# A change to a kernel

A Trainium2 kernel in Tile. Each change is traced through the code before it is run; then its result is given, and at the end why.

## The inputs

From the reference program:

~~~python
D_MODEL = 1024
BATCH = 1
SEQ = 512
DEPTH = 1
DEC_BATCH = 1
DEC_SEQ = 64
PAST_LEN = 512
CHUNK = 64
HEAD_DIM = 64
N_HEADS = D_MODEL // HEAD_DIM
RWKV_W = N_HEADS * HEAD_DIM
LORA_W = 64
LORA_A = 64
LORA_G = 128
SHIFT_W = 3 * RWKV_W + LORA_W + LORA_A + LORA_G
GMLP_W = D_MODEL
GMLP_CHUNK = 128
GMLP_GC = 128
GMLP_GROUPS = GMLP_W // GMLP_GC
IN_W = SHIFT_W + 2 * GMLP_W + 2 * D_MODEL
D_FF = -(-8 * D_MODEL // (3 * 256)) * 256
RMS_EPS = 1e-6
GN_EPS = 64e-5
LN_EPS = 1e-5
kernel_name = "rwkv7_gmlp_griffin_merge_stream_step"
_drawn_inputs = setup_inputs
def setup_inputs(seed: int = 0) -> dict:
    key = jax.random.key(seed)
    ks = jax.random.split(key, 32)
    nrm = lambda k, shape, s: jax.random.normal(k, shape, jnp.float32) * s
    L = DEPTH
    return {
        "x_prompt": nrm(ks[0], (BATCH, SEQ, D_MODEL), 1.0),
        "x_sample": nrm(ks[1], (DEC_BATCH, DEC_SEQ, D_MODEL), 1.0),
        "state_shift": nrm(ks[2], (L, DEC_BATCH, 1, SHIFT_W), 1.0),
        "state_wkv": nrm(ks[3], (L, DEC_BATCH, N_HEADS, HEAD_DIM, HEAD_DIM), 0.1),
        "g_pre_mix": 1.0 + nrm(ks[4], (L, D_MODEL), 0.05),
        "w_in": nrm(ks[5], (L, D_MODEL, IN_W), D_MODEL ** -0.5),
        "mu_shift": jax.random.uniform(ks[6], (L, SHIFT_W), jnp.float32),
        "w0": jax.random.uniform(ks[7], (L, RWKV_W), jnp.float32, -4.0, -0.5),
        "w_lora_w": nrm(ks[8], (L, LORA_W, RWKV_W), 0.5 * LORA_W ** -0.5),
        "a0": nrm(ks[9], (L, RWKV_W), 0.1),
        "w_lora_a": nrm(ks[10], (L, LORA_A, RWKV_W), 0.5 * LORA_A ** -0.5),
        "w_lora_g": nrm(ks[11], (L, LORA_G, RWKV_W), LORA_G ** -0.5),
        "k_k": 0.85 + nrm(ks[12], (L, RWKV_W), 0.05),
        "k_a": 1.0 + nrm(ks[13], (L, RWKV_W), 0.05),
        "r_k": nrm(ks[14], (L, N_HEADS, HEAD_DIM), 0.1),
        "gn_g": 1.0 + nrm(ks[15], (L, RWKV_W), 0.05),
        "gn_b": nrm(ks[16], (L, RWKV_W), 0.01),
        "ln_v_g": 1.0 + nrm(ks[17], (L, GMLP_W), 0.05),
        "ln_v_b": nrm(ks[18], (L, GMLP_W), 0.01),
        "w_spatial": nrm(ks[19], (L, GMLP_GROUPS, GMLP_CHUNK, GMLP_CHUNK), GMLP_CHUNK ** -0.5),
        "b_spatial": 1.0 + nrm(ks[20], (L, GMLP_GROUPS, GMLP_CHUNK), 0.05),
        "w_proj_a": nrm(ks[21], (L, RWKV_W, D_MODEL), RWKV_W ** -0.5),
        "w_proj_b": nrm(ks[22], (L, GMLP_W, D_MODEL), GMLP_W ** -0.5),
        "w_o": nrm(ks[23], (L, D_MODEL, D_MODEL), D_MODEL ** -0.5),
        "g_post_mix": 1.0 + nrm(ks[24], (L, D_MODEL), 0.05),
        "g_pre_ffn": 1.0 + nrm(ks[25], (L, D_MODEL), 0.05),
        "w_gate": nrm(ks[26], (L, D_MODEL, D_FF), D_MODEL ** -0.5),
        "w_up": nrm(ks[27], (L, D_MODEL, D_FF), D_MODEL ** -0.5),
        "w_down": nrm(ks[28], (L, D_FF, D_MODEL), D_FF ** -0.5),
        "g_post_ffn": 1.0 + nrm(ks[29], (L, D_MODEL), 0.05),
    }
def setup_inputs(seed=0):
    import zlib
    import numpy as np
    out = dict(_drawn_inputs(seed))
    spreads = {}
    factors = {'gn_g': 3.276, 'gn_b': 27.933, 'ln_v_b': 5.817, 'b_spatial': 2.839}
    for name, (base, spread) in spreads.items():
        noise = np.random.default_rng([zlib.crc32(name.encode()), seed]).standard_normal(out[name].shape)
        drawn = base * np.exp(spread * noise) if base else spread * noise
        out[name] = __import__('jax').numpy.asarray(drawn.astype(out[name].dtype))
    for name, factor in factors.items():
        out[name] = (out[name] * factor).astype(out[name].dtype)
    return out
~~~

## The kernel

This version passes the check below. Parts that the changes do not touch are left out, as marked.

~~~python
import numpy as np
import concourse.bass as bass
from concourse import mybir
F32 = mybir.dt.float32
F32R = mybir.dt.float32r
ACT = mybir.ActivationFunctionType
ALU = mybir.AluOpType
AX = mybir.AxisListType
PSUM = bass.MemoryType.PSUM
P = 128
D = 1024
TS = 64
TP = 512
T = TS + TP
HALF = T // 2
NH = 16
HD = 64
NPAIR = NH // 2
NCH = T // 64
SHIFT_W = 3328
D_FF = 2816
NFF = D_FF // P
KD = D // P
RMS_EPS = 1e-6
GN_EPS = 64e-5
LN_EPS = 1e-5
CDEC = float(np.exp(-0.5))
WB = 3
# ... lines 29 to 37 stand in the diff
ZOFF = 448
BLK_R, BLK_K, BLK_V, BLK_DW, BLK_DG = 0, 8, 16, 24, 25
BLK_U, BLK_GV, BLK_GA, BLK_GB = 26, 34, 42, 50
VEC = {}
# ... lines 42 to 84 left out
    lo = np.stack([np.concatenate([ww, ww]), np.concatenate([wa, wa]), wg])
# ... lines 86 to 91 left out
OUTS = {
# ... lines 93 to 101 left out
    st = lambda v: np.asarray(v).reshape(NH, HD, HD).transpose(0, 2, 1)[None, None]
# ... lines 103 to 107 left out
class Weave:
    def __init__(self):
        self.now = 0.0
        self.events = {}
        self.items, self.queue, self.cur = [], [], None
    def signal(self, *ev):
        self.events[ev] = self.now
    def ready(self, w):
        if isinstance(w, tuple):
            ev, lat = w
            return self.events[ev] + lat if ev in self.events else None
        return w
# ... lines 120 to 143 left out
    def run(self, *streams):
        waits = {s: 0.0 for s in streams}
        while waits if streams else True:
            go, first = None, None
            for s in waits:
                t = self.ready(waits[s])
                if t is not None and t <= self.now:
                    go = s
                    break
                if t is not None:
                    first = t if first is None else min(first, t)
            if go is not None:
                try:
                    w = next(go)
                    waits[go] = w if isinstance(w, tuple) else self.now + w
                except StopIteration:
                    del waits[go]
                continue
            if self.cur is None:
                self.cur = self.begin()
            if self.cur is not None:
                try:
                    if not next(self.cur):
                        continue
                except StopIteration:
                    self.cur = None
                    continue
            if first is None:
                assert not streams, "no stream can go on"
                return
            self.now = first
def layer(tc, I, O):
    from contextlib import ExitStack
    nc = tc.nc
    pe, dve, act, pool, sp = nc.tensor, nc.vector, nc.scalar, nc.gpsimd, nc.sync
    f = lambda t: t.bitcast(F32)
    def mk(name, **kw):
        es = ExitStack()
        return es, es.enter_context(tc.tile_pool(name=name, bufs=1, **kw))
    ps_es, psum = mk("ps", space=PSUM)
    nb = {"d": 2, "a": 2}
    c_es, cp = mk("const")
    w_es, wp = mk("weights")
    cst = cp.tile([P, NCST], F32, name="cst")
    vec = cp.tile([P, NVEC], F32, name="vec")
    ident = cst[:, C_ID:C_ID + P]
    bones = cst[:, C_ONES:C_ONES + P]
    mask = cst[:, C_MASK:C_MASK + P]
    tril = cst[:, C_TRIL:C_TRIL + P]
    x0 = cst[0:3 * NU, C_X0:C_X0 + 11 * 32]
    one = cst[:, C_ONE:C_ONE + 1]
    V = lambda n, j=0: vec[:, VEC[n] + j:VEC[n] + j + 1]
    VS = lambda n, k: vec[:, VEC[n]:VEC[n] + k]
    ps2 = lambda name: psum.tile([P, 1024], F32, tag="d", bufs=nb["d"], name=name)
    ps1 = lambda name: psum.tile([P, 512], F32, tag="a", bufs=nb["a"], name=name)
    ps1c = lambda name, tag="pc": psum.tile([P, 512], F32, tag=tag, bufs=1, name=name)
    flat = lambda ps: ps[:, OFF:OFF + T]
    zflat = lambda ps: ps[:, ZOFF:ZOFF + T]
    HS = (slice(0, HALF), slice(HALF, T))
    HALVES = ((OFF, OFF + HALF, 0, HALF), (512, 512 + HALF, HALF, T))
    clk = Weave()
    def mmul(out, lhsT, rhs, **kw):
        n = 1
        for d in rhs.shape[1:]:
            n *= d
        clk.now += n * (1 if rhs.dtype == F32R else 4) / 2400
        return pe.matmul(out, lhsT, rhs, **kw)
    def mtrans(out, in_, idn):
        clk.now += in_.shape[0] * 4 / 2400
        return pe.transpose(out, in_, idn)
    def wraw(src):
# ... lines 215 to 224 stand in the diff
            c1 = min(c0 + 512, cols)
            keep(pool.tensor_tensor(lo[:, c0:c1], raw[:, c0:c1], f(hi[:, c0:c1]), ALU.subtract))
        return hi, lo
    def wload(src):
# ... lines 229 to 234 stand in the diff
        for n, (w, x) in enumerate(((hi, xh), (hi, xl), (lo, xh))):
            for h in halves:
                o0, o1, t0, t1 = HALVES[h]
                dst = ps[:, o0:o1] if outs is None else outs[h]
                mmul(dst, w[:, ws], x[k][:, t0:t1], start=k == 0 and n == 0, stop=k == kts - 1 and n == 2)
    def dense(ps, wsrc, xh, xl, kts=KD):
        for k0 in range(0, kts, KD):
            wb = wload(wsrc[:, k0 * P:min(k0 + KD, kts) * P])
# ... lines 243 to 250 stand in the diff
        else:
            act.activation(hi, src, ACT.Copy, scale=scale)
            dve.scalar_tensor_tensor(lo, src, scale, f(hi), ALU.mult, ALU.subtract)
        return hi, lo
    GRP = [(0, 64)] + [(64 + 128 * n, 128) for n in range(4)]
    def rstd_cols(out, m, sq, starts, s=None):
# ... lines 257 to 263 stand in the diff
    dve.memset(chalf, 0.5)
    mhalf = cp.tile([P, 10], F32, name="mhalf")
    dve.memset(mhalf, -0.5)
    d_ga = tc.dram_tile([8, P, T], F32, name="d_ga")
    d_gb = tc.dram_tile([8, P, T], F32, name="d_gb")
    d_u = tc.dram_tile([8, P, T], F32, name="d_u")
    d_oa = tc.dram_tile([8, P, T], F32, name="d_oa")
# ... lines 271 to 276 stand in the diff
        def body(ws):
            ps = ps2("pj")
            for k in range(KD):
                for h in range(2):
# ... lines 281 to 286 left out
    def shift_block(name, base, p_):
        def done(ps):
            EV[p_][name] = shifted(base + p_, name, ps=ps)
            clk.signal(name, p_)
        after = ("elem", p_ - 1) if p_ > 0 else None
# ... lines 292 to 298 stand in the diff
                act.activation(st, flat(ps), ACT.Copy)
            sp.dma_start(dst[j], st)
        return project(base + j, done, need)
    def gv_quarter(qd):
        def body(ws):
            for j, (t0, n) in enumerate(GRP):
                dst = ps2("gv")[0:n, 0:256]
                for k in range(KD):
                    hi, lo = ws[k // 4]
                    wsl = slice((k % 4) * 256, (k % 4) * 256 + 256)
# ... lines 309 to 319 stand in the diff
            if p_ > 0 or nm == "v":
                clk.items.append(shift_block(nm, b, p_))
        for _ in range(FILL[p_]):
            clk.items.append(spill(*fillers.pop(0)))
    clk.items += [gv_quarter(qd) for qd in range(4)]
    clk.items += [spill(*x_, need=("chain", NPAIR - 1)) for x_ in fillers]
    def shifted(blk, tag, pieces=None, ps=None, tp=None):
# ... lines 327 to 332 left out
        else:
            src = o
            for ps, hs in pieces:
                dve.tensor_tensor(o[:, hs], ps, rs0[:, hs], ALU.mult)
            act.activation(shc[:, blk, :], o[:, TS - 1:T:T - TS], ACT.Copy)
        act.activation(q[:, 1:T + 1], src, ACT.Copy, scale=V("mu", blk))
        act.activation(q[:, 0:TS + 1:TS], first[:, blk, :], ACT.Copy)
        with tc.high_priority(HPO):
# ... lines 341 to 347 stand in the diff
    x, uh, ul, wf = [], [], [], []
    for k in range(KD):
        t = xp.tile([P, T], F32, name=f"x{k}")
# ... lines 351 to 356 left out
    first = cp.tile([P, 26, 2], F32, name="first")
# ... lines 358 to 389 left out
    with tc.manual_schedule(engines={mybir.EngineType.PE}):
        rb = ps2("rb")
# ... lines 392 to 403 left out
        for k in range(1, KD):
            mm(pk, wf[2], uh, ul, k, KD)
        kr = []
        for ps in (pk, None):
# ... lines 408 to 414 stand in the diff
    xw = shifted(BLK_DW, "r", list(zip(pf[0], HS)), tp=xp)
    tw = xp.tile([P, T], F32, tag="v", name="tw")
    act.activation(tw[0:64], xw[0:64], ACT.Tanh)
# ... lines 418 to 425 left out
    act.activation(tg, xg, ACT.Tanh, scale=0.5)
    dve.tensor_scalar(tg, tg, 0.5, 0.5, ALU.mult, ALU.add)
    dgh, dgl = split(lp, tg, "dg")
    hh, hl = [], []
    for k in range(KD):
        t = xp.tile([P, T], F32, tag="xsq", bufs=4, name="xn")
        dve.scalar_tensor_tensor(t, x[k], V("g_pre_mix", k), rs0, ALU.mult, ALU.mult)
        a, b = split(hp, t, f"h{k}")
# ... lines 434 to 439 stand in the diff
    def lora_raw(hp_):
        raw = lp.tile([P, 3 * P], F32, tag="lraw", bufs=1, name="lraw")
        sp.dma_start(raw, I["w_lora"][hp_].rearrange("p a b -> p (a b)"))
        return raw
    def lora_w(raw, pin=True):
        parts = []
        keep = tc.keep_in_program_order if pin else lambda ins: ins
# ... lines 447 to 453 left out
    def elementwise(E):
        hp_ = E["hp"]
# ... lines 456 to 461 left out
        for dst, w0, own, xx, b0 in ((sgf, 0, slice(0, 64), dwr, 0), (ta, 128, slice(64, 128), dar, 8)):
# ... lines 463 to 468 left out
        act.activation(sgf, sgf, ACT.Identity, scale=0.5, bias=chalf)
# ... lines 470 to 476 left out
        act.activation(EN, L, ACT.Exp, scale=CDEC)
# ... lines 478 to 482 left out
        act.activation(q2, k, ACT.Square, scale=V("k_k", hp_))
        aq = ep.tile([P, T], F32, tag="aq", name="aq")
        act.activation(aq, ta, ACT.Identity, scale=nkk[:, hp_:hp_ + 1], bias=nkk[:, hp_:hp_ + 1])
        act.activation(ta, ta, ACT.Identity, scale=hka[:, hp_:hp_ + 1], bias=omka[:, hp_:hp_ + 1])
# ... lines 487 to 491 left out
        for j, (t0, _) in enumerate(GRP):
# ... lines 493 to 513 left out
        r3 = r.rearrange("p (c t) -> p c t", t=64)
# ... lines 515 to 564 left out
        SV = rp.tile([P, NCH, 2, HD], F32, tag="SV", bufs=2, name="SV")
# ... lines 566 to 577 left out
        for h in range(2):
            rows = slice(64 - 64 * h, 128 - 64 * h)
            act.activation(ZV[rows, :, h, :], SV[rows, :, h, :], ACT.Copy)
            rows = slice(64 * h, 64 * h + 64)
            act.activation(SV[rows, 0, h, :], s0[rows, hp_, :], ACT.Copy)
# ... lines 583 to 589 stand in the diff
            mmul(sb[:, 0:HALF], bones, rk[:, hs], start=True, stop=True)
            dve.tensor_tensor(bonus[:, hs], sb[:, 0:HALF], v[:, hs], ALU.mult)
            yield LAT["bo"]
# ... lines 593 to 596 left out
    def inverse(E):
# ... lines 598 to 605 left out
        with tc.high_priority(UPR):
            tmp = rp.tile([n, 96], F32, tag="Xt", name="Xt")
            for s in range(0, 31):
                w, r = 31 - s, s // 3 + 1
                t3 = tmp[:, 0:r * w].rearrange("u (j t) -> u j t", t=w)
                ins = dve.tensor_tensor(t3, X[:, 0:r, s:s + 1].broadcast_to([n, r, w]), M[:, s:s + 1, s + 1:32].broadcast_to([n, r, w]), ALU.mult)
# ... lines 612 to 642 left out
        for h in range(2):
            a0 = 64 * h
            src = pp[a0:a0 + 32, 0:NCH * 32].rearrange("p (c t) -> p c t", t=32)
            act.activation(AB[a0:a0 + 32, :, 32:64], src, ACT.Copy)
# ... lines 647 to 653 stand in the diff
        for c in range(NCH + 1):
            if c < NCH:
                pc = ps1c("pc")
# ... lines 657 to 681 left out
            for h in range(2):
                dst = Sf[HR[h], 0 if c == 0 else 1, :] if c in (0, NCH - 1) else SV[HR[h], c + 1, h, :]
# ... lines 684 to 686 left out
            yield LAT["S"]
        E["Y"] = Y
        clk.signal("chain", hp_)
# ... lines 690 to 707 stand in the diff
            dve.tensor_tensor(yn[0:64, 0, h, :], y[rows, 0, :], mb[rows, 0].broadcast_to([64, HD]), ALU.mult)
            for par in range(2):
# ... lines 710 to 716 stand in the diff
                t0, n = GRP[j]
                mtrans(pt[:, t0 - c0:t0 - c0 + n], yn[0:n, j].rearrange("p h v -> p (h v)"), ident[0:n, 0:n])
            act.activation(o[:, c0:c1], pt[:, 0:c1 - c0], ACT.Identity, scale=V("gn_g", hp_), bias=V("gn_b", hp_))
            yield LAT["to1"]
        dve.tensor_tensor(o, o, E["bonus"], ALU.add)
        yield LAT["g"]
        for hs in HS:
            ps = ps1("g")
            for n, (w, xx) in enumerate(((lh, dgh), (lh, dgl), (ll, dgh))):
                mmul(ps[:, 0:HALF], w, xx[:, hs], start=n == 0, stop=n == 2)
            dve.tensor_tensor(o[:, hs], o[:, hs], ps[:, 0:HALF], ALU.mult)
# ... lines 728 to 733 stand in the diff
                yield (("elem", p_ - 1), 0.0)
# ... lines 735 to 743 stand in the diff
            yield from inverse(EV[p_])
    def chain_all():
        for p_ in range(NPAIR):
            yield (("inv", p_), LAT["ch0"])
            yield (("elem", p_), LAT["ch1"])
            yield from chain(EV[p_])
    def fin_all():
# ... lines 751 to 974 stand in the diff
def kernel(**inputs):
    import concourse.bacc as bacc
    import concourse.tile as tile
# ... lines 978 to 980 left out
    I = {k[3:]: nc.dram_tensor(k, v.shape, mybir.dt.from_np(v.dtype), kind="ExternalInput").ap() for k, v in arrays.items()}
    O = {k: nc.dram_tensor(f"out_{k}", s, F32, kind="ExternalOutput").ap() for k, s in OUTS.items()}
# ... lines 983 to 986 left out
~~~

## The check

Each version is built for the chip and then run in the instruction-level simulator with its race detector on. The run must end, and the outputs must be finite and agree with the reference within bounds. A version can fail by a data race, a semaphore race, a deadlock, NaN or inf, wrong values, a read of memory that it has not written, or a refusal by the build. The simulator fills memory that was never written with NaN and refuses most reads of bytes that still belong to an earlier tile. Tile gives a tile its slot at its first write; tiles of one tag take their slots in the order in which the code first writes them, while other ready work may be reordered; a deadlock over slots is found when the kernel is built. The race detector takes semaphore waits and drains, with what follows from them, as order. Queue order serves between TensorE's matmuls and transposes, except in the row-tile case below; on another engine it does not order a compute instruction's write after an earlier compute instruction's read, whatever the distance. It also counts as data races, when nothing orders them, two engines on one PSUM bank and 32-partition quadrant, reads included; two matmuls from different row tiles of one tiling mode into one bank and quadrant; and two Pool instructions in which different Q7 cores both read or both write the same 16 partitions, the cores being counted from each operand's start partition. A wait on an engine's compute instruction covers its earlier compute instructions. Most reads of SBUF or PSUM bytes last written under another tensor's name are refused, padding included.

## Change 1, to the kernel above

~~~diff
--- before.py
+++ after.py
@@ -29,9 +29,11 @@
 HPO = 3000
 TCKW = dict(schedule_with_timeline_sim=True)
 UPR = 0
-FILL = (3, 3, 3, 3, 3, 3, 3, 1)
+OAE = (0, 0, 0, 0, 0, 0, 0, 0)
+FILL = (3, 3, 3, 3, 3, 3, 2, 0)
 LAT = {
     "z0": 5.0, "z": 1.3, "n2": 4.0, "rnb": 2.5, "am0": 3.0, "am": 0.6, "tb0": 3.0, "tb": 0.6, "tv0": 2.5, "tv": 0.6, "bo0": 1.5, "bo": 0.6,
+    "ln": 1.5, "oa": 4.5, "oaj": 0.8, "z1": 1.0, "zz": 2.9, "rs": 1.5, "rb": 2.6, "f": 1.0, "f0": 2.0, "sq": 0.45,
     "M": 7.0, "U": 27.0, "mp": 1.8, "mu": 1.5, "ch0": 1.5, "ch1": 1.5, "W": 0.9, "Z": 0.9, "S": 0.9, "gn1": 2.7, "gn2": 3.2, "to": 2.7, "to1": 0.6, "g": 1.5,
 }
 OFF = 224
@@ -215,10 +217,9 @@
         raw = wp.tile([P, KD * P], F32, tag="raw", bufs=2, name="raw")
         sp.dma_start(raw[:, :src.shape[1]], src)
         return raw, src.shape[1]
-    def wsplit(rawc, pin=False):
+    def wsplit(rawc, pin=False, own=None):
         raw, cols = rawc
-        hi = wp.tile([P, KD * P], F32R, tag="whi", bufs=WB, name="whi")
-        lo = wp.tile([P, KD * P], F32R, tag="wlo", bufs=WB, name="wlo")
+        hi, lo = own or [wp.tile([P, KD * P], F32R, tag=tag, bufs=WB, name=tag) for tag in ("whi", "wlo")]
         keep = tc.keep_in_program_order if pin else lambda ins: ins
         keep(act.activation(hi[:, :cols], raw[:, :cols], ACT.Copy))
         for c0 in range(0, cols, 512):
@@ -229,6 +230,20 @@
         return wsplit(wraw(src))
     def wblock(wsrc, kts=KD):
         return [wload(wsrc[:, k * P:min(k + KD, kts) * P]) for k in range(0, kts, KD)]
+    def ahead(todo):
+        raws, done = [], {}
+        def load():
+            if todo:
+                key, src, own = todo.pop(0)
+                raws.append((key, wraw(src), own))
+        def split_next(n=1):
+            for _ in range(n):
+                if raws:
+                    key, raw, own = raws.pop(0)
+                    done.setdefault(key, []).append(wsplit(raw, pin=True, own=own and own()))
+                    load()
+        load()
+        return done, load, split_next
     def mm(ps, wb, xh, xl, k, kts, halves=(0, 1), outs=None):
         hi, lo = wb[k // KD]
         ws = slice((k % KD) * P, (k % KD + 1) * P)
@@ -243,8 +258,8 @@
             for k in range(k0, min(k0 + KD, kts)):
                 mm(ps, {k0 // KD: wb}, xh, xl, k, kts)
     def split(p, src, name, scale=None, eng=dve):
-        hi = p.tile([P, T], F32R, name=name + "h")
-        lo = p.tile([P, T], F32R, name=name + "l")
+        hi = p.tile([P, T], F32R, tag=name + "h", bufs=1, name=name + "h")
+        lo = p.tile([P, T], F32R, tag=name + "l", bufs=1, name=name + "l")
         if scale is None:
             act.activation(hi, src, ACT.Copy)
             eng.tensor_tensor(lo, src, f(hi), ALU.subtract)
@@ -257,7 +272,8 @@
         s = ps1("rs") if s is None else s
         n = len(starts)
         for j, t0 in enumerate(starts):
-            pe.matmul(s[:, j:j + 1], sq[:, t0:t0 + P], one, start=True, stop=True)
+            mmul(s[:, j:j + 1], sq[:, t0:t0 + P], one, start=True, stop=True)
+            clk.now += 0.1
         dve.tensor_scalar(m[:, 0:n], s[:, 0:n], 1.0 / D, RMS_EPS, ALU.mult, ALU.add)
         pool.tensor_tensor(out[:, 0:n], m[:, 0:n], mhalf[:, 0:n], ALU.pow)
     chalf = cp.tile([P, 1], F32, name="chalf")
@@ -271,6 +287,10 @@
     d_x1 = tc.dram_tile([8, P, T], F32, name="d_x1")
     d_inv = [tc.dram_tile([2, 2, NCH, 2, 32, 32], F32, name=f"d_inv{g}") for g in range(NPAIR)]
     EV = [{"hp": p_} for p_ in range(NPAIR)]
+    R = {}
+    def until(*ev):
+        while ev not in clk.events:
+            yield True
     def item(need, srcs, body):
         return (need, lambda: [wraw(src) for src in srcs], lambda raws: [wsplit(r, pin=True) for r in raws], body)
     def project(blk, done, need=None, after=None):
@@ -292,7 +312,7 @@
         return project(base + p_, done, need=("A", p_ - 1) if p_ > 0 else None, after=after)
     def spill(base, j, dst, need=None):
         def done(ps):
-            st = lp.tile([P, T], F32, tag="st", bufs=2, name="st")
+            st = wp.tile([P, T], F32, tag="st", bufs=2, name="st")
             if base != BLK_U:
                 act.activation(st, flat(ps), ACT.Tanh, scale=0.5)
             else:
@@ -309,11 +329,10 @@
                     for i, (xx, w) in enumerate(((hh, hi), (hl, hi), (hh, lo))):
                         mmul(dst, xx[k][:, t0:t0 + n], w[:, wsl], start=k == 0 and i == 0, stop=k == KD - 1 and i == 2)
                     yield
-                while ("vn",) not in clk.events:
-                    yield True
-                act.activation(late["vn"][0:n, j, qd * 256:(qd + 1) * 256], dst, ACT.Copy)
+                yield from until("vn")
+                act.activation(R["vn"][j][0:n, qd * 256:(qd + 1) * 256], dst, ACT.Copy)
+            clk.signal("gv", qd)
         return item(("A", NPAIR - 1), [I["w_gv"][qd, i] for i in range(2)], body)
-    late = {}
     fillers = [(b, j, dst) for b, dst in ((BLK_GA, d_ga), (BLK_GB, d_gb), (BLK_U, d_u)) for j in range(8)]
     for p_ in range(NPAIR):
         for nm, b in (("k", BLK_K), ("r", BLK_R), ("v", BLK_V)):
@@ -341,7 +360,7 @@
             dve.scalar_tensor_tensor(o, src, omm[:, blk:blk + 1], q[:, 0:T], ALU.mult, ALU.add)
         return o
     h_es, hp = mk("hpool", side="right")
-    l_es, lp = mk("lora")
+    l_es, lp = mk("lora", side="right")
     x_es, xp = mk("xpool")
     act.dma_start(vec, I["vec"])
     act.dma_start(cst, I["cst"])
@@ -408,7 +427,7 @@
             if ps is None:
                 ps = ps2("pr")
                 dense(ps, I["w_in"][BLK_R], uh, ul)
-            st = lp.tile([P, T], F32, tag="st", bufs=2, name="st")
+            st = wp.tile([P, T], F32, tag="st", bufs=2, name="st")
             act.activation(st, flat(ps), ACT.Copy)
             kr.append(st)
     clk.prepare()
@@ -434,6 +453,7 @@
         hh.append(a)
         hl.append(b)
     x_es.close()
+    r2_es, rp2 = mk("rwkv2", side="right")
     r_es, rp = mk("rwkv", side="right")
     e_es, ep = mk("elem")
     CG = ((0, 4), (4, 8), (8, 9))
@@ -583,7 +603,7 @@
             pool.memset(SV[rows, 1, h, :], 0.0)
         rk = q2
         dve.scalar_tensor_tensor(rk, r, V("r_k", hp_), km, ALU.mult, ALU.mult)
-        bonus = rp.tile([P, T], F32, tag="bonus", bufs=2, name="bonus")
+        bonus = rp2.tile([P, T], F32, tag="bonus", bufs=2, name="bonus")
         yield LAT["bo0"]
         for hs in HS:
             sb = ps1("bo")
@@ -647,7 +667,7 @@
         clk.signal("inv", E["hp"])
     def chain(E):
         AR, AB, BKt, SV, ZV, eC, hp_ = (E[n] for n in ("AR", "AB", "BKt", "SV", "ZV", "eC", "hp"))
-        Y = rp.tile([P, NCH, HD], F32, tag="Y", bufs=2, name="Y")
+        Y = rp2.tile([P, NCH, HD], F32, tag="Y", bufs=2, name="Y")
         Sf = rp.tile([P, 2, HD], F32, tag="Sf", name="Sf")
         HR = (slice(0, 64), slice(64, 128))
         py = None
@@ -690,18 +710,18 @@
     def finish(E):
         hp_, y = E["hp"], E["Y"]
         lh, ll = E["lg"]
-        m = rp.tile([P, NCH], F32, tag="gm", name="gm")
+        m = rp2.tile([P, NCH], F32, tag="gm", name="gm")
         dve.tensor_reduce(m, y, AX.X, ALU.add)
         dve.tensor_scalar(m, m, 1.0 / HD, None, ALU.mult)
         dve.tensor_tensor(y, y, m.unsqueeze(2).broadcast_to([P, NCH, HD]), ALU.subtract)
-        q = rp.tile([P, NCH, HD], F32, tag="gq", name="gq")
+        q = rp2.tile([P, NCH, HD], F32, tag="gq", name="gq")
         act.activation(q, y, ACT.Square)
         yield LAT["gn1"]
         dve.tensor_reduce(m, q, AX.X, ALU.add)
         dve.tensor_scalar(m, m, 1.0 / HD, GN_EPS, ALU.mult, ALU.add)
         pool.tensor_tensor(m, m, mhalf[:, 0:NCH], ALU.pow)
         yield LAT["gn2"]
-        yn = rp.tile([P, 5, 2, HD], F32, tag="yn", name="yn")
+        yn = rp2.tile([P, 5, 2, HD], F32, tag="yn", name="yn")
         mb = m.unsqueeze(2)
         for h in range(2):
             rows = slice(64 * h, 64 * h + 64)
@@ -710,7 +730,7 @@
                 dve.tensor_tensor(yn[64 * par:64 * par + 64, 1:5, h, :], y[rows, 1 + par:NCH:2, :],
                                   mb[rows, 1 + par:NCH:2].broadcast_to([64, 4, HD]), ALU.mult)
         yield LAT["to"]
-        o = rp.tile([P, T], F32, tag="gq", name="oo")
+        o = rp2.tile([P, T], F32, tag="gq", name="oo")
         for c0, c1, js in ((0, 320, (0, 1, 2)), (320, T, (3, 4))):
             pt = ps1("to")
             for j in js:
@@ -728,6 +748,8 @@
             yield 0.0
         sp.dma_start(d_oa[hp_], o)
         clk.signal("oa", hp_)
+    def slot(i, dt=F32):
+        return R["gp"].tile([P, D], dt, tag=f"s{i}", bufs=1, name=f"s{i}")
     def elem_all():
         for p_ in range(NPAIR):
             if p_ > 0:
@@ -735,9 +757,12 @@
             yield from elementwise(EV[p_])
         sp.dma_start(O["shift"], shc)
         e_es.close()
-        late["es"], late["gp"] = mk("gmlp")
-        late["vn"] = late["gp"].tile([P, 5, D], F32, name="vn")
+        R["g"], R["gp"] = mk("gmlp")
+        R["vn"] = [slot(j) for j in range(5)]
         clk.signal("vn")
+        R["ln"] = [slot(5 + i) for i in range(2)]
+        for i in range(2):
+            sp.dma_start(R["ln"][i], I["rows"][i:i + 1, :].broadcast_to([P, D]))
     def inv_all():
         for p_ in range(NPAIR):
             yield (("A", p_), 0.0)
@@ -751,224 +776,338 @@
         for p_ in range(NPAIR):
             yield (("chain", p_), 0.0)
             yield from finish(EV[p_])
+    oas, obs, ms, fs, ds = ([], []), ([], []), ([], []), ([], []), ([], [])
+    def keepers(xs, pair):
+        xs[0].append(pair[0])
+        xs[1].append(pair[1])
+    def mixed(name, **kw):
+        return R["mp"].tile([P, T], F32, tag=name, name=name, **{"bufs": 1, **kw})
+    def oa_all():
+        yield (("chain", NPAIR - 1), 0.0)
+        r_es.close()
+        R["m"], R["mp"] = mk("merge")
+        raw = []
+        wide = lambda n: R["mp"].tile([P, D], F32, tag=n, bufs=1, name=n)
+        def load(j):
+            raw.append(wide(("bias", "wsT")[j - 2])[:, 0:T] if j in (2, 3) else mixed(("gin", "", "zb", "xt")[j // 2], bufs=2))
+            sp.dma_start(raw[j], d_oa[j])
+        def cut(j):
+            keepers(oas, split(R["mp"], raw[j], f"m{j}", eng=(dve, pool)[OAE[j]]))
+        for j in range(NPAIR - 1):
+            load(j)
+        yield LAT["oa"]
+        for j in range(NPAIR - 1):
+            cut(j)
+            if j == 3:
+                R["bias"], R["wsT"] = wide("bias"), wide("wsT")
+                sp.dma_start(R["bias"], I["rows"][2:3, :].broadcast_to([P, D]))
+                sp.dma_start(R["wsT"].rearrange("p (g t) -> p g t", t=P), I["wsT"])
+            yield LAT["oaj"]
+        clk.signal("mp")
+        yield (("oa", NPAIR - 1), 0.0)
+        load(NPAIR - 1)
+        yield LAT["oa"]
+        cut(NPAIR - 1)
+        yield (("behind",), 0.0)
+        r2_es.close()
+        l_es.close()
+        h_es.close()
+        R["d0"], R["dp0"] = mk("hidden0", side="right")
+        R["x"], R["xf"] = mk("xf", side="right")
+        R["f"], R["fp"] = mk("ffnin", side="right")
+        R["m2"], R["map"] = mk("merge2")
+        clk.signal("xf")
+    def ln_all():
+        yield (("gv", 3), LAT["ln"])
+        gp, (gain, shift) = R["gp"], R["ln"]
+        for vn, (_, n) in zip(R["vn"], GRP):
+            st = gp.tile([P, 2, 6], F32, tag="bst", bufs=2, name="bst")
+            for i in range(2):
+                dve.bn_stats(st[0:n, i, :], vn[0:n, i * 512:(i + 1) * 512])
+            mv = gp.tile([P, 2], F32, tag="bmv", bufs=2, name="bmv")
+            dve.bn_aggr(mv[0:n], st[0:n])
+            rs = gp.tile([P, 1], F32, tag="brs", bufs=2, name="brs")
+            dve.tensor_scalar(rs[0:n], mv[0:n, 1:2], LN_EPS, None, ALU.add)
+            pool.tensor_tensor(rs[0:n], rs[0:n], mhalf[0:n, 0:1], ALU.pow)
+            mr = gp.tile([P, 1], F32, tag="bmr", bufs=2, name="bmr")
+            dve.scalar_tensor_tensor(mr[0:n], mv[0:n, 0:1], -1.0, rs[0:n], ALU.mult, ALU.mult)
+            act.activation(vn[0:n], vn[0:n], ACT.Identity, scale=rs[0:n, 0:1], bias=mr[0:n, 0:1])
+            for i in range(2):
+                cs = slice(i * 512, (i + 1) * 512)
+                pool.tensor_tensor(vn[0:n, cs], vn[0:n, cs], gain[0:n, cs], ALU.mult)
+                dve.tensor_tensor(vn[0:n, cs], vn[0:n, cs], shift[0:n, cs], ALU.add)
+            if n == 64:
+                sp.dma_start(O["vn_s"], vn[0:64])
+            yield 0.0
+        clk.signal("ln")
+    def half_sum(j):
+        return R["map"].tile([P, T], F32, tag=f"y{j}", bufs=1, name=f"y{j}")
+    def gate_in(src):
+        t = mixed("gin", bufs=2)
+        sp.dma_start(t, src)
+        return t
+    def ob_all():
+        yield (("ln",), 0.0)
+        yield (("mp",), 0.0)
+        wsT3 = R["wsT"].rearrange("p (g t) -> p g t", t=P)
+        pool.tensor_tensor(wsT3, wsT3, tril.unsqueeze(1).broadcast_to([P, 8, P]), ALU.mult)
+        yield (("xf",), LAT["z1"])
+        for g in range(8):
+            pz = [psum.tile([P, 512], F32, tag="h", bufs=6, name="z") for _ in range(2)]
+            gs = slice(g * P, (g + 1) * P)
+            mmul(pz[0][:, 0:64], R["vn"][0][0:64, gs], wsT3[0:64, g, 0:64], start=True, stop=True)
+            for c in range(4):
+                mmul(pz[1][:, c * P:(c + 1) * P], R["vn"][1 + c][:, gs], wsT3[:, g, :], start=True, stop=True)
+            zb = mixed("zb", bufs=2)
+            bs = R["bias"][:, gs]
+            dve.tensor_tensor(zb[:, 0:64], pz[0][:, 0:64], bs[:, 0:64], ALU.add)
+            dve.tensor_tensor(zb[:, 64:T].rearrange("p (c t) -> p c t", t=P), pz[1].rearrange("p (c t) -> p c t", t=P),
+                              bs.unsqueeze(1).broadcast_to([P, 4, P]), ALU.add)
+            ut = gate_in(d_u[g])
+            pool.tensor_tensor(zb, zb, ut, ALU.mult)
+            keepers(obs, split(R["xf"], zb, f"x{g}"))
+            yield LAT["zz"]
+    NLAST, NF = 5, 2
+    CONV = (0, 1, 6, 2, 7, 3, 4, 5)
+    STEPS = {(0, 0): 2, (1, 0): 2, (2, 0): 2, (3, 0): 1, (4, 1): 1, (5, 1): 1, (6, 1): 1, (7, 1): 1}
+    def own(i):
+        return lambda: (slot(2 * i, F32R), slot(2 * i + 1, F32R))
+    todo = [((n, j), I[n][j], None) for n in ("w_proj_a", "w_proj_b") for j in range(8)]
+    todo += [(("w_o", j), I["w_o"][j], own(j - 6) if j > 5 else None) for j in CONV]
+    todo += [((n, j), I[n][j], own(0) if (j, n) == (NF - 1, "w_up") else None) for j in range(NFF) for n in ("w_gate", "w_up")]
+    todo += [(("w_down", j), I["w_down"][j][:, k0 * P:min(k0 + KD, NFF) * P], None) for j in range(8) for k0 in range(0, NFF, KD)]
+    psh = lambda name: psum.tile([P, 512], F32, tag="h", bufs=6, name=name)[:, 0:HALF]
+    def whole(name, wb, xs, kts, step=None, ps=None, ks=None):
+        ps = [psh(name) for _ in range(2)] if ps is None else ps
+        for k in range(kts) if ks is None else ks:
+            while len(xs[0]) <= k:
+                yield True
+            if step is not None and k % KD == 0:
+                step()
+            mm(None, wb, xs[0], xs[1], k, kts, outs=ps)
+            yield
+        return ps
+    def half_product(name, wb, xs, kts, h, step=None, ready=lambda k: True):
+        dst = psh(name)
+        for k in range(kts):
+            while not ready(k):
+                yield True
+            if step is not None and k % KD == 0:
+                step()
+            mm(None, wb, xs[0], xs[1], k, kts, halves=(h,), outs={h: dst})
+            yield
+        return dst
+    def normed_product(ev, ws, name, step, xs, kts, nlast, evac):
+        wb = lambda j: ws.setdefault((name, j), [])
+        for j in range(8 - nlast):
+            ps = yield from whole("po", wb(j), xs, kts, lambda: step(j, 0))
+            for h in range(2):
+                evac(j, ps[h], HS[h])
+        for h in range(2):
+            for j in range(8 - nlast, 8):
+                ps = yield from half_product("po", wb(j), xs, kts, h, lambda: step(j, h))
+                evac(j, ps, HS[h])
+            clk.signal(ev, h)
+    STARTS = ((0, 128, 160), (288, 416, 448))
+    def square_sum(q, acc, src, first, hs, eng=dve):
+        if first:
+            act.activation(acc[:, hs], src, ACT.Square)
+        else:
+            q = q()
+            act.activation(q[:, hs], src, ACT.Square)
+            eng.tensor_tensor(acc[:, hs], acc[:, hs], q[:, hs], ALU.add)
+    def rstd_row(p, acc, h, tag):
+        m = p.tile([P, 3], F32, tag=tag + "m", bufs=2, name="rm")
+        r = p.tile([P, 3], F32, tag=tag + "r", bufs=2, name="rr")
+        rstd_cols(r, m, acc, STARTS[h])
+        yield LAT["rb"]
+        b = ps1("rb")
+        for j, t0 in enumerate(STARTS[h]):
+            t0 -= h * HALF
+            mmul(b[:, t0:t0 + P], r[:, j:j + 1].broadcast_to([P, P]), ident, start=True, stop=True)
+        return b[:, 0:HALF]
+    mix_q = lambda: mixed("zb", bufs=2)
+    y, xt = [], []
+    def evac1(j, ps, hs):
+        act.activation(y[j][:, hs], ps, ACT.Copy, scale=V("g_post_mix", j))
+        square_sum(mix_q, R["acc1"], ps, j == 0, hs)
+    fcount = [0, 0]
+    def norm1(h):
+        hs = HS[h]
+        yield (("po", h), LAT["rs"])
+        b = yield from rstd_row(R["fp"], R["acc1"], h, "r1")
+        keep = tc.keep_in_program_order
+        fh, fl = fs
+        for j in range(9):
+            if j < 8:
+                keep(dve.tensor_tensor(y[j][:, hs], y[j][:, hs], b, ALU.mult))
+                keep(dve.tensor_tensor(y[j][:, hs], y[j][:, hs], xt[j][:, hs], ALU.add))
+                act.activation(fh[j][:, hs], y[j][:, hs], ACT.Copy, scale=V("g_pre_ffn", j))
+            if j > 0:
+                keep(dve.scalar_tensor_tensor(fl[j - 1][:, hs], y[j - 1][:, hs], V("g_pre_ffn", j - 1), f(fh[j - 1][:, hs]), ALU.mult, ALU.subtract))
+                fcount[h] = j
+            yield LAT["f0"] if j == 0 else LAT["f"]
+        clk.signal("y", h)
+    def norm2(h):
+        hs = HS[h]
+        yield (("y", h), 0.0)
+        for j in range(8):
+            square_sum(mix_q, R["acc2"], y[j][:, hs], j == 0, hs, pool)
+            yield LAT["sq"]
+        yield LAT["rs"]
+        b = yield from rstd_row(R["fp"], R["acc2"], h, "r2")
+        act.activation(R["rs2"][:, hs], b, ACT.Copy)
+        clk.signal("rs2", h)
+    def swiglu(j, pgu, ts):
+        rs2 = R["rs2"]
+        dh, dl = ds
+        g = R["fp"].tile([P, T], F32, tag="fg", bufs=1, name="fg")
+        for h, (pg, _) in pgu.items():
+            dve.tensor_tensor(g[:, HS[h]], pg, rs2[:, HS[h]], ALU.mult)
+        t = R["fp"].tile([P, T], F32, tag="ft", bufs=1, name="ft")
+        act.activation(t[:, ts], g[:, ts], ACT.Tanh, scale=0.5)
+        dve.scalar_tensor_tensor(t[:, ts], t[:, ts], 1.0, g[:, ts], ALU.add, ALU.mult)
+        pool.tensor_tensor(t[:, ts], t[:, ts], rs2[:, ts], ALU.mult)
+        for h, (_, pu) in pgu.items():
+            dve.tensor_tensor(t[:, HS[h]], t[:, HS[h]], pu, ALU.mult)
+        act.activation(dh[j][:, ts], t[:, ts], ACT.Copy, scale=0.5)
+        dve.scalar_tensor_tensor(dl[j][:, ts], t[:, ts], 0.5, f(dh[j][:, ts]), ALU.mult, ALU.subtract)
+    halfway = {}
+    def hidden():
+        yield (("y", 1), 0.0)
+        for h in range(2):
+            for j in range(NF):
+                yield (("fp", h, j), 0.0)
+                yield (("rs2", h), 0.0)
+                swiglu(j, {h: halfway[h, j]}, HS[h])
+                clk.signal("d", h, j)
+        for j in range(8):
+            sp.dma_start(d_x1[j], y[j])
+        R["m2"].close()
+        R["m"].close()
+        R["g"].close()
+        R["d"], dp = mk("hidden")
+        for j in range(NF, NFF):
+            for x, n in zip(ds, "hl"):
+                x.append(dp.tile([P, T], F32R, name=f"d{j}{n}"))
+        clk.signal("hidden")
+    out_q = lambda: R["op"].tile([P, T], F32, tag="nsq", bufs=2, name="nsq")
+    def evac3(j, ps, hs):
+        act.activation(R["y2"][j][:, hs], ps, ACT.Copy, scale=V("g_post_ffn", j))
+        square_sum(out_q, R["acc3"], ps, j == 0, hs)
+    def norm3(h):
+        hs = HS[h]
+        yield (("pd", h), LAT["rs"])
+        y2, x1 = R["y2"], R["x1"]
+        b = yield from rstd_row(R["op"], R["acc3"], h, "r3")
+        for j in range(8):
+            dve.tensor_tensor(y2[j][:, hs], y2[j][:, hs], b, ALU.mult)
+            (pool if j % 2 == 0 else dve).tensor_tensor(y2[j][:, hs], y2[j][:, hs], x1[j][:, hs], ALU.add)
+            sp.dma_start(O["yT"][j][:, hs], y2[j][:, hs])
+    def behind(ws, split_next):
+        nonlocal ps_es, psum
+        clk.signal("behind")
+        ps_es.close()
+        ps_es, psum = mk("ps2", space=PSUM)
+        ps1("rs")
+        def pa_done(j, t, ps):
+            o = half_sum(j)
+            for h in range(2):
+                dve.scalar_tensor_tensor(o[:, HS[h]], t[:, HS[h]], 1.0, ps[h], ALU.add, ALU.mult)
+            y.append(o)
+        yield from until("mp")
+        early = []
+        for j in range(3):
+            split_next(j < 2)
+            early.append((yield from whole("pa", ws["w_proj_a", j], oas, KD, ks=range(KD - 1))))
+        for j in range(3):
+            t = gate_in(d_ga[j])
+            yield from whole("pa", ws["w_proj_a", j], oas, KD, ps=early[j], ks=(KD - 1,))
+            split_next(j == 0)
+            yield from until("xf")
+            pa_done(j, t, early[j])
+        for j in range(3, 8):
+            t = gate_in(d_ga[j])
+            split_next()
+            pa_done(j, t, (yield from whole("pa", ws["w_proj_a", j], oas, KD)))
+        ma = list(y)
+        for j in range(8):
+            t = gate_in(d_gb[j])
+            split_next()
+            ps = yield from whole("pb", ws["w_proj_b", j], obs, KD)
+            for h in range(2):
+                dve.scalar_tensor_tensor(t[:, HS[h]], t[:, HS[h]], 1.0, ps[h], ALU.add, ALU.mult)
+            pool.tensor_tensor(ma[j], ma[j], t, ALU.add)
+            keepers(ms, split(R["mp"], ma[j], f"m{j}", scale=0.5))
+        y[:] = [half_sum(j) for j in range(8)]
+        R["acc1"], R["acc2"] = [mixed("gin", bufs=2) for _ in range(2)]
+        R["rs2"] = R["fp"].tile([P, T], F32, name="rs2")
+        for j in range(8):
+            if j < 3:
+                xt.append(slot(4 + j))
+            elif j < 5:
+                xt.append(R["mp"].tile([P, D], F32, tag=("bias", "wsT")[j - 3], bufs=1, name="xt"))
+            elif j < 7:
+                xt.append(mixed("xt", bufs=2))
+            else:
+                xt.append(R["fp"].tile([P, T], F32, name="xt"))
+            sp.dma_start(xt[j][:, 0:T], I["xT"][:, j, :])
+        for j in range(8):
+            keepers(fs, [R["xf"].tile([P, T], F32R, tag=f"x{j}{n}", bufs=1, name=f"f{j}{n}") for n in "hl"])
+        yield from normed_product("po", ws, "w_o", lambda j, h: split_next(STEPS.get((j, h), 0)), ms, KD, NLAST, evac1)
+        for j in range(NF):
+            for x, n in zip(ds, "hl"):
+                x.append(R["dp0"].tile([P, T], F32R, name=f"d{j}{n}"))
+        for h in range(2):
+            for j in range(NF):
+                halfway[h, j] = []
+                for n in ("w_gate", "w_up"):
+                    if (h, j, n) == (1, 1, "w_gate"):
+                        yield from until("d", 0, 0)
+                    if h == 1:
+                        yield from until("y", 0)
+                    ps = yield from half_product("fp", ws[n, j], fs, KD, h, None, lambda k: fcount[h] > k)
+                    halfway[h, j].append(ps)
+                    if h == 1:
+                        split_next()
+                clk.signal("fp", h, j)
+        for j in range(NF, NFF):
+            pgu = []
+            for n in ("w_gate", "w_up"):
+                if (j, n) == (NF, "w_gate"):
+                    yield from until("d", 0, 1)
+                if (j, n) == (NF, "w_up"):
+                    yield from until("hidden")
+                split_next()
+                pgu.append((yield from whole("fg", ws[n, j], fs, KD)))
+            swiglu(j, dict(enumerate(zip(*pgu))), slice(0, T))
+        R["f"].close()
+        R["x"].close()
+        R["o"], op = mk("outp", side="right")
+        R["op"] = op
+        R["y2"] = [op.tile([P, T], F32, name=f"o{j}") for j in range(8)]
+        R["acc3"] = op.tile([P, T], F32, name="acc3")
+        R["x1"] = [op.tile([P, T], F32, name=f"x1{j}") for j in range(8)]
+        for j in range(8):
+            sp.dma_start(R["x1"][j], d_x1[j])
+        yield from normed_product("pd", ws, "w_down", lambda j, h: split_next(), ds, NFF, 1, evac3)
+    def behind_split(started):
+        ws, load, split_next = started
+        split_next()
+        load()
+        return ws, split_next
+    clk.items.append((("chain", NPAIR - 1), lambda: ahead(todo), behind_split, lambda started: behind(*started)))
     with tc.manual_schedule(engines={mybir.EngineType.PE}):
         lora = {0: lora_w(lora_raw(0), pin=False)}
         EV[0]["k"] = shifted(BLK_K, "k", [(kr[0], slice(0, T))])
         EV[0]["r"] = shifted(BLK_R, "r", [(kr[1], slice(0, T))])
         clk.signal("k", 0)
         clk.signal("r", 0)
-        clk.run(chain_all(), fin_all(), inv_all(), elem_all())
-    vn, g_es = late["vn"], late["es"]
-    r_es.close()
-    clk.run()
-    m_es, mp = mk("mergea", side="right")
-    oa_es, oap = mk("oa", side="right")
-    z_es, zp = mk("gmlp2")
-    rows = zp.tile([P, 3, D], F32, name="rows")
-    for i in range(3):
-        sp.dma_start(rows[:, i, :], I["rows"][i:i + 1, :].broadcast_to([P, D]))
-    wsT = zp.tile([P, 8, P], F32, name="wsT")
-    sp.dma_start(wsT, I["wsT"])
-    pool.tensor_tensor(wsT, wsT, tril.unsqueeze(1).broadcast_to([P, 8, P]), ALU.mult)
-    oah, oal = [], []
-    for j in range(8):
-        t = oap.tile([P, T], F32, tag="oa", bufs=2, name="oa")
-        sp.dma_start(t, d_oa[j])
-        a, b = split(oap, t, f"oa{j}")
-        oah.append(a)
-        oal.append(b)
-    ps_es.close()
-    ps_es, psum = mk("ps2", space=PSUM)
-    nb = {"d": 3, "a": 2}
-    def gate_in(src):
-        t = mp.tile([P, T], F32, tag="gin", bufs=2, name="gin")
-        sp.dma_start(t, src)
-        return t
-    ma = []
-    for j in range(8):
-        ps = ps2("pa")
-        dense(ps, I["w_proj_a"][j], oah, oal)
-        t = gate_in(d_ga[j])
-        o = mp.tile([P, T], F32, name=f"ma{j}")
-        dve.scalar_tensor_tensor(o, t, 1.0, flat(ps), ALU.add, ALU.mult)
-        ma.append(o)
-        if j < 5:
-            n = GRP[j][1]
-            st = zp.tile([P, 2, 6], F32, tag="bst", bufs=2, name="bst")
-            for i in range(2):
-                dve.bn_stats(st[0:n, i, :], vn[0:n, j, i * 512:(i + 1) * 512])
-            mv = zp.tile([P, 2], F32, tag="bmv", bufs=2, name="bmv")
-            dve.bn_aggr(mv[0:n], st[0:n])
-            rs = zp.tile([P, 1], F32, tag="brs", bufs=2, name="brs")
-            dve.tensor_scalar(rs[0:n], mv[0:n, 1:2], LN_EPS, None, ALU.add)
-            pool.tensor_tensor(rs[0:n], rs[0:n], mhalf[0:n, 0:1], ALU.pow)
-            dve.scalar_tensor_tensor(vn[0:n, j, :], vn[0:n, j, :], mv[0:n, 0:1], rows[0:n, 0, :], ALU.subtract, ALU.mult)
-            dve.scalar_tensor_tensor(vn[0:n, j, :], vn[0:n, j, :], rs[0:n, 0:1], rows[0:n, 1, :], ALU.mult, ALU.add)
-            if j == 0:
-                sp.dma_start(O["vn_s"], vn[0:64, 0, :])
-    oa_es.close()
-    ob_es, obp = mk("ob", side="right")
-    obh, obl = [], []
-    for g in range(8):
-        ps = ps2("z")
-        pe.matmul(ps[:, ZOFF:ZOFF + 64], vn[0:64, 0, g * P:(g + 1) * P], wsT[0:64, g, 0:64], start=True, stop=True)
-        for c in range(4):
-            pe.matmul(ps[:, 512 + c * P:512 + (c + 1) * P], vn[:, 1 + c, g * P:(g + 1) * P], wsT[:, g, :], start=True, stop=True)
-        zb = zp.tile([P, T], F32, tag="zb", bufs=3, name="zb")
-        bs = rows[:, 2, g * P:(g + 1) * P]
-        dve.tensor_tensor(zb[:, 0:64], ps[:, ZOFF:ZOFF + 64], bs[:, 0:64], ALU.add)
-        dve.tensor_tensor(zb[:, 64:T].rearrange("p (c t) -> p c t", t=P), ps[:, 512:1024].rearrange("p (c t) -> p c t", t=P),
-                          bs.unsqueeze(1).broadcast_to([P, 4, P]), ALU.add)
-        ut = gate_in(d_u[g])
-        pool.tensor_tensor(zb, zb, ut, ALU.mult)
-        a, b = split(obp, zb, f"ob{g}")
-        obh.append(a)
-        obl.append(b)
-    z_es.close()
-    g_es.close()
-    l_es.close()
-    m2_es, m2p = mk("merge")
-    mh, ml = [], []
-    for j in range(8):
-        ps = ps2("pb")
-        dense(ps, I["w_proj_b"][j], obh, obl)
-        t = gate_in(d_gb[j])
-        dve.scalar_tensor_tensor(t, t, 1.0, flat(ps), ALU.add, ALU.mult)
-        pool.tensor_tensor(ma[j], ma[j], t, ALU.add)
-        a, b = split(m2p, ma[j], f"m{j}", scale=0.5)
-        mh.append(a)
-        ml.append(b)
-    ob_es.close()
-    m_es.close()
-    h_es.close()
-    STARTS = ((0, 128, 160), (288, 416, 448))
-    def square_sum(p, acc, src, first, hs):
-        if first:
-            act.activation(acc[:, hs], src, ACT.Square)
-        else:
-            q = p.tile([P, T], F32, tag="nsq", bufs=2, name="nsq")
-            act.activation(q[:, hs], src, ACT.Square)
-            dve.tensor_tensor(acc[:, hs], acc[:, hs], q[:, hs], ALU.add)
-    def rstd_row(p, out, acc, h, tag):
-        m = p.tile([P, 3], F32, tag=tag + "m", bufs=2, name="rm")
-        r = p.tile([P, 3], F32, tag=tag + "r", bufs=2, name="rr")
-        rstd_cols(r, m, acc, STARTS[h])
-        b = ps1("rb")
-        for j, t0 in enumerate(STARTS[h]):
-            t0 -= h * HALF
-            pe.matmul(b[:, t0:t0 + P], r[:, j:j + 1].broadcast_to([P, P]), ident, start=True, stop=True)
-        if out is None:
-            return b[:, 0:HALF]
-        act.activation(out[:, HS[h]], b[:, 0:HALF], ACT.Copy)
-        return out[:, HS[h]]
-    def normed_product(p, wname, xh, xl, kts, nlast, evac, after):
-        for j in range(8 - nlast):
-            ps = ps2("po")
-            dense(ps, I[wname][j], xh, xl, kts)
-            evac(j, flat(ps), slice(0, T))
-        last = range(8 - nlast, 8)
-        pss = {j: ps2("po") for j in last}
-        wb = {}
-        for h in range(2):
-            for j in last:
-                if h == 0:
-                    wb[j] = wblock(I[wname][j], kts)
-                for k in range(kts):
-                    mm(pss[j], wb[j], xh, xl, k, kts, halves=(h,))
-                o0, o1, t0, t1 = HALVES[h]
-                evac(j, pss[j][:, o0:o1], HS[h])
-            after(h)
-    f_es, fp = mk("ffnin", side="right")
-    y_es, yp = mk("mixout")
-    y = [yp.tile([P, T], F32, name=f"y{j}") for j in range(8)]
-    acc1 = yp.tile([P, T], F32, name="acc1")
-    acc2 = yp.tile([P, T], F32, name="acc2")
-    rs2 = fp.tile([P, T], F32, name="rs2")
-    fh = [fp.tile([P, T], F32R, name=f"f{j}h") for j in range(8)]
-    fl = [fp.tile([P, T], F32R, name=f"f{j}l") for j in range(8)]
-    xt = []
-    for j in range(8):
-        t = yp.tile([P, T], F32, name=f"xt{j}")
-        sp.dma_start(t, I["xT"][:, j, :])
-        xt.append(t)
-    def evac1(j, ps, hs):
-        act.activation(y[j][:, hs], ps, ACT.Copy, scale=V("g_post_mix", j))
-        square_sum(yp, acc1, ps, j == 0, hs)
-    def after1(h):
-        hs = HS[h]
-        b = rstd_row(yp, None, acc1, h, "r1")
-        for j in range(8):
-            dve.tensor_tensor(y[j][:, hs], y[j][:, hs], b, ALU.mult)
-            dve.tensor_tensor(y[j][:, hs], y[j][:, hs], xt[j][:, hs], ALU.add)
-            act.activation(fh[j][:, hs], y[j][:, hs], ACT.Copy, scale=V("g_pre_ffn", j))
-            dve.scalar_tensor_tensor(fl[j][:, hs], y[j][:, hs], V("g_pre_ffn", j), f(fh[j][:, hs]), ALU.mult, ALU.subtract)
-    def after1b(h):
-        hs = HS[h]
-        for j in range(8):
-            square_sum(yp, acc2, y[j][:, hs], j == 0, hs)
-        rstd_row(yp, rs2, acc2, h, "r2")
-    normed_product(yp, "w_o", mh, ml, KD, 3, evac1, after1)
-    after1b(0)
-    after1b(1)
-    for j in range(8):
-        sp.dma_start(d_x1[j], y[j])
-    y_es.close()
-    m2_es.close()
-    hid_es, dp = mk("hidden")
-    s_es, sgp = mk("swiglu")
-    dh, dl = [], []
-    def swiglu(j, pg, pu):
-        g = sgp.tile([P, T], F32, tag="fg", bufs=1, name="fg")
-        dve.tensor_tensor(g, flat(pg), rs2, ALU.mult)
-        t = sgp.tile([P, T], F32, tag="ft", bufs=1, name="ft")
-        act.activation(t, g, ACT.Tanh, scale=0.5)
-        dve.scalar_tensor_tensor(t, t, 1.0, g, ALU.add, ALU.mult)
-        pool.tensor_tensor(t, t, rs2, ALU.mult)
-        dve.tensor_tensor(t, t, flat(pu), ALU.mult)
-        a, b = split(dp, t, f"d{j}", scale=0.5)
-        dh.append(a)
-        dl.append(b)
-    nf = 1
-    blocks = [(n, j) for j in range(nf) for n in ("w_gate", "w_up")]
-    pss = {b: ps2("fp") for b in blocks}
-    wb = {}
-    for h in range(2):
-        for b in blocks:
-            if h == 0:
-                wb[b] = wblock(I[b[0]][b[1]])
-            for k in range(KD):
-                mm(pss[b], wb[b], fh, fl, k, KD, halves=(h,))
-    for j in range(nf):
-        swiglu(j, pss["w_gate", j], pss["w_up", j])
-    for j in range(nf, NFF):
-        pg = ps2("fg")
-        dense(pg, I["w_gate"][j], fh, fl)
-        pu = ps2("fu")
-        dense(pu, I["w_up"][j], fh, fl)
-        swiglu(j, pg, pu)
-    s_es.close()
-    f_es.close()
-    o_es, op = mk("outp", side="right")
-    y2 = [op.tile([P, T], F32, name=f"o{j}") for j in range(8)]
-    acc3 = op.tile([P, T], F32, name="acc3")
-    xt = []
-    for j in range(8):
-        t = op.tile([P, T], F32, name=f"x1{j}")
-        sp.dma_start(t, d_x1[j])
-        xt.append(t)
-    def evac3(j, ps, hs):
-        act.activation(y2[j][:, hs], ps, ACT.Copy, scale=V("g_post_ffn", j))
-        square_sum(op, acc3, ps, j == 0, hs)
-    def after3(h):
-        hs = HS[h]
-        b = rstd_row(op, None, acc3, h, "r3")
-        for j in range(8):
-            dve.tensor_tensor(y2[j][:, hs], y2[j][:, hs], b, ALU.mult)
-            (pool if j % 2 == 0 else dve).tensor_tensor(y2[j][:, hs], y2[j][:, hs], xt[j][:, hs], ALU.add)
-            sp.dma_start(O["yT"][j][:, hs], y2[j][:, hs])
-    normed_product(op, "w_down", dh, dl, NFF, 1, evac3, after3)
-    o_es.close()
-    hid_es.close()
+        clk.run(chain_all(), fin_all(), inv_all(), elem_all(), norm1(0), norm1(1), norm2(0), norm2(1), hidden(), oa_all(), ob_all(),
+                ln_all(), norm3(0), norm3(1))
+    R["o"].close()
+    R["d0"].close()
+    R["d"].close()
     w_es.close()
     c_es.close()
     ps_es.close()
~~~

### Trace

1. Hunks in order.
- `FILL` sums to 20 of 24 fillers. `OAE` and new `LAT` keys are added.
- `wsplit(own=)` takes outside tiles instead of tags `whi`/`wlo` (`WB = 3`). `ahead` queues loads (`raw`, 2 slots) and pinned splits.
- `split` gets explicit one-slot tags. `rstd_cols` uses `mmul`. `R` and `until` are added.
- `st` moves to `wp`; `vn` becomes slots `s0..s4`; `lora` goes right; `bonus`, `Y` and the `finish` tiles move to `rp2`.
- The tail becomes streams plus the item `behind`, with PSUM tags `h` (6) and `a` (2).

2. Pool nesting. Right side: `hpool`, `lora`, `rwkv2`, `rwkv` close as r, r2, l, h; then `hidden0`, `xf`, `ffnin` close f, x. Left side: `gmlp`, `merge`, `merge2` close m2, m, g. Each side closes last-opened first. Of the right side's pools, `finish` uses only `rp2` and `lp` tiles in the printed lines, and those pools close after `("oa", 7)`.

3. SBUF after `"xf"`, bytes per partition. Weights 8192+24576+4608 = 37376; `gmlp` 7×4096+320 = 28992; `merge` 22×2304+8192 = 58880; `merge2` 18432; `hidden0` 9216; `xf` 36864; `ffnin` 4×2304+256 = 9472. The sum is 199232, against about 212,800 usable. The sizes of `const` are in lines left out, so the total cannot be formed; about 13 KiB remain for it.

4. PSUM. Six `h` banks plus two `a` banks make 8. `early` holds 3×2 = 6 `h` tiles while `finish(7)` draws on `a`. `ob_all` takes `pz` only `LAT["z1"]` after `"xf"`, by which time `pa_done(0)` has been written. The 64-row matmul goes to `pz[0]`, the 128-row ones to `pz[1]`, two banks. `evac1` and `evac3` read a bank from ScalarE only; `swiglu` and `pa_done` from VectorE only. Every product starts with `start=k == 0 and n == 0` in its own tile.

5. Tag reuse. In `load`, j=0,1 use `gin`, 2,3 `bias`/`wsT`, 4,5 `zb`, 6,7 `xt`: within each slot count. The real `bias` and `wsT` follow `cut(3)`. `ms` reuses `m{j}` after all `pa` products, `fs` reuses `x{j}` after all `pb` products, `y[j]` reuses `y{j}` after `split` of `ma[j]`. `xt` in `s4..s6` follows `ln_all` and the `z` matmuls and is read at `[:, hs]`, inside the loaded `0:T`. `fcount[h] > k` holds the reads of `fh`/`fl` behind their writes.

6. Weight slots up to `w_o`. `behind_split` splits a0; `split_next(j < 2)` adds a1, a2: three live. a3 follows the last k of a0. From j=3 each product is preceded by the split of the next block, ending with o0. `STEPS` with `CONV`: (0,0) o1, o6 (own); (1,0) o2, o7 (own); (2,0) o3, o4 into the slots of o0, o1; (3,0) o5 into o2's. At h=1: gate0 replaces o3, up0 o4, gate1 o5, up1 goes to `own(0)` after o6. Each split finds a slot whose reader is already written.

7. Weight slots in the FFN. `if h == 1: split_next()` runs four times. After gate0: gate2. After up0: up2. After gate1: gate3. After up1: up3, but up1 sat in `s0`/`s1` and frees no `whi` slot. The three slots hold gate2, up2, gate3, none yet multiplied. up3 waits for gate2's matmuls. With `("d", 0, 1)` already signalled, the j=2 loop runs `split_next()` with no yield in between: gate4, which waits for up2's matmuls. Both splits are `keep(act.activation(hi...))` and `keep(pool.tensor_tensor(lo...))`.

8. Can gate2 run? `hidden` writes `swiglu(0, h=0)` before gate1 at h=1, and `swiglu(1, h=0)` directly after, since its events exist and streams go before the item. That frees two banks ahead of the up3 split. gate2 runs and up3 gets its slot; this wait resolves.

9. Can up2 run? Live `h` tiles then: four from h=1 plus two of gate2, six. up2 needs the two of `halfway[1, 0]`, released by `swiglu(0, h=1)`. That needs `act.activation(R["rs2"][:, hs], b, ACT.Copy)`, the `ACT.Tanh`, and `pool.tensor_tensor(t, t, rs2)`. Is this written before or after the gate4 split?

10. The clock. One `mm` half step is 3×288/2400 = 0.36; a half product 2.88. Let y1 be the signal `("y", 1)`. The four h=0 products take 11.5 after `("po", 1)`, while `norm1(1)` takes at least 1.5+2.6+2.0+8×1.0 = 14.1. `fcount[1] = 8` is set 1.0 before y1; gate0 ends near y1−0.36. up0, gate1, up1 add 8.64, and `rstd_cols` 0.3: the gate4 split is written near y1+8.6. `norm2(1)` yields eight times 0.45, each rounded to two steps (0.72) while the item runs: 5.76, then 1.5+0.3+2.6. The `rs2` copy is written near y1+10.2. It comes after the gate4 split, and `swiglu(0, h=1)` later still.

11. The cycle. The gate4 split on ScalarE waits for a `whi` slot; that slot frees when up2's matmuls finish; those wait for an `h` bank; the bank frees after the `rs2` copy and the tanh, both on ScalarE and written behind the split. The Trainium skill, "PSUM — Partial Sum Buffer", states that the ScalarE and GpSimdE queues are strict FIFO; that a split held at its written place blocks what follows when the kernel is built is an assumption of this step. The body of `keep_in_program_order` is not printed; the step takes the name as written. If later unpinned work may pass a pinned instruction, the cycle opens.

12. Later trips. At j≥3 the split of gate j+2 waits for up j, whose banks come from `swiglu(j-1)`, written earlier; the split of up j+2 waits for gate j+1, the third pair of banks. In `w_down` each split waits for the next chunk, and j=7 keeps its three chunks in three slots for both halves. No further cycle appears there.

13. Weighing. Values, banks and tag reuse close in steps 4 to 6. Space is open by the unprinted `const` pool, a possible refusal. The slot count in step 7 is certain: five blocks are written against three slots, and step 10 puts the releasing ScalarE work behind a pinned split. The forecast is a deadlock over `whi`/`wlo` and `h` slots at up2, found when the kernel is built.

Verdict before the run: it deadlocks (chance of passing: 33 in 100).

### Result

The version deadlocked.

~~~text
DeadlockException: Deadlock detected!
Tile s4_9222 (needed by I-9223, InstDMACopy from kernel.py::1054) is waiting for a slot of tag 's4' (without tag= or offset=, a tile's tag is its name) of pool 'gmlp' (bufs=1); all of that tag's slots are held by s4_6778.
Tile xt_9228 (needed by I-9229, InstDMACopy from kernel.py::1054) is waiting for a slot of tag 'bias' of pool 'merge' (bufs=1); all of that tag's slots are held by bias_7801.
Tile xt_9230 (needed by I-9231, InstDMACopy from kernel.py::1054) is waiting for a slot of tag 'wsT' of pool 'merge' (bufs=1); all of that tag's slots are held by wsT_7802.
Tile raw_8278 (needed by I-8279, InstDMACopy from kernel.py::218) is waiting for a slot of tag 'raw' (without tag= or offset=, a tile's tag is its name) of pool 'weights' (bufs=2); all of that tag's slots are held by raw_8041, raw_8124.
Tile gin_8283 (needed by I-8284, InstDMACopy from kernel.py::847) is waiting for a slot of tag 'gin' (without tag= or offset=, a tile's tag is its name) of pool 'merge' (bufs=2); all of that tag's slots are held by gin_8240, gin_8265.
Tile z_8230 (needed by I-8232, InstMatmult from kernel.py::212) is waiting for a slot of tag 'h' of pool 'ps2' (bufs=6); all of that tag's slots are held by pa_8043, pa_8044, pa_8126, pa_8127, pa_8204, pa_8205.
If the tiles on a line above must be live at the same time, raise bufs= for their tag or give some of them another tag.
  line 1122, in kernel: with tile.TileContext(nc, **TCKW) as tc:
~~~

## Trying a fix

The `h` line decides it: `z_8230`, first bank of `pz` in `ob_all`, needs a slot, and six `pa` tiles hold all six. `pa_8204` and `pa_8205` are the third `early` pair. The 24 numbers from 8206 to 8229 fit four k steps of six matmuls, so z is written inside `early[2]`. TensorE keeps written order. Thus I-8232 stands before the last k of `early[0]`, whose `pa_done` would free two banks: a cycle. The `gin`, `raw`, `s4`, `bias` and `wsT` lines follow from it. The change's `yield (("xf",), LAT["z1"])` is at fault: `oa_all` may signal `xf` as soon as `behind` has begun, so step 4's ordering claim fails. A repair can order z after the early products' evacuation. An event does so; a longer latency would only guess.

~~~diff
--- before.py
+++ after.py
@@ -852,5 +852,5 @@
         wsT3 = R["wsT"].rearrange("p (g t) -> p g t", t=P)
         pool.tensor_tensor(wsT3, wsT3, tril.unsqueeze(1).broadcast_to([P, 8, P]), ALU.mult)
-        yield (("xf",), LAT["z1"])
+        yield (("early",), LAT["z1"])
         for g in range(8):
             pz = [psum.tile([P, 512], F32, tag="h", bufs=6, name="z") for _ in range(2)]
@@ -1027,4 +1027,5 @@
             yield from until("xf")
             pa_done(j, t, early[j])
+        clk.signal("early")
         for j in range(3, 8):
             t = gate_in(d_ga[j])
~~~

The event comes after the third `pa_done`, itself behind `until("xf")`, so `xf` pools exist and all six banks have written readers. Later one product and one z pair need four banks, and `gin` holds one gate and one `d_u` tile. No stream needed for `early` waits on `ob_all`. The later z times shift the clock. The cycle that steps 7 to 11 suspect at up2 may have been hidden, and the size of `const` is unprinted; both keep the chance moderate. Chance of passing: 57 in 100.

The patched version passed the check.

The run confirms that the new wait removes the deadlock and that no second fault stood behind it in the check; the patched version was not run on a chip. The patch cures the fault, because an event now puts the first `z` pair behind the evacuations. It gives up the overlap of that pair with the `early` products. Whether a signal after the first `pa_done` would do was not tried.

## Why change 1 failed

The rule that decides: PE instructions inside `manual_schedule` keep the order in which the streams write them, so the readers that release a bank may depend only on matmuls that are written before the one that needs it. The Trainium skill, "PSUM — Partial Sum Buffer", adds that matmuls start in program order.

Before the change, `z` was written after the whole `pa` loop, and each `pa` product was complete and had its reader before the next began. In that stretch no set of open accumulations could fill the tag.

On a chip. The build stops while the instructions are being ordered, so no program exists and nothing reaches a chip.

The trace in hindsight. The outcome was reached by a wrong cause. Step 4 passed the real fault: "by which time `pa_done(0)` has been written" is false, since the first `z` pair came while all six `early` tiles were live. Step 13's "at up2" is false: the block is at the first `z` matmul. Its "Values, banks and tag reuse close in steps 4 to 6" is false for the banks, since it repeats the error of step 4.

Step 11 decided the forecast and rested on a guess about the unprinted `keep_in_program_order`. The patched version leaves those FFN lines unchanged and builds, so that cycle does not close there. The run does not tell whether unpinned ScalarE work passes the waiting split or the clock estimate of step 10 is off. The space doubt of step 3 is settled: the patched version has the same pools and passes.

To carry over. Where interleaved streams write matmuls in a fixed PE order and share one PSUM tag, check for each new tile that an event or the written order of one stream, not a latency estimate, places it after the matmuls and readers that release the slots it needs, whenever open accumulations can hold them all.
